# Rework of the seven-product feed-forward: sign convention, engines that build the forms, DRAM scratch holding ready-made forms, weight layout and tile tags

A Trainium2 kernel in Tile, reviewed for correctness before it was run.

## The reference

~~~python
import jax, jax.numpy as jnp
from jax import lax
import numpy as np
D_MODEL = 1024
BATCH = 1
SEQ = 1024
DEPTH = 2
DEC_BATCH = 1
DEC_SEQ = 64
PAST_LEN = 512
CHUNK = 64
N_EVEN = DEPTH - DEPTH // 2
N_ODD = DEPTH // 2
A_HEADS = 8
A_HEAD_DIM = D_MODEL // 16
A_WIDTH = A_HEADS * A_HEAD_DIM
A_BLOCK = 128
POOL_WINDOWS = (2, 4, 8, 16)
B_GROUPS = len(POOL_WINDOWS)
B_GROUP_DIM = D_MODEL // 8
B_WIDTH = B_GROUPS * B_GROUP_DIM
POOL_HIST = max(POOL_WINDOWS) - 1
C_WIDTH = D_MODEL // 2
C_KERNEL = 31
D_WIDTH = D_MODEL // 2
D_KERNEL = 3
EVEN_IN = 2 * A_WIDTH + B_WIDTH
ODD_IN = 2 * C_WIDTH + 3 * D_WIDTH
MIX_WIDTH = A_WIDTH + B_WIDTH
D_FF = 4 * D_MODEL
EPS = 1e-6
kernel_name = "hybrid_chunkmlp_pool_conformer_shortconv_step"
def rms_norm(x, g):
    xf = x.astype(jnp.float32)
    y = xf * lax.rsqrt(jnp.mean(xf * xf, axis=-1, keepdims=True) + EPS)
    return (y * g.astype(jnp.float32)).astype(x.dtype)
def layer_norm(x, g, b):
    xf = x.astype(jnp.float32)
    mu = jnp.mean(xf, axis=-1, keepdims=True)
    xc = xf - mu
    y = xc * lax.rsqrt(jnp.mean(xc * xc, axis=-1, keepdims=True) + EPS)
    return (y * g.astype(jnp.float32) + b.astype(jnp.float32)).astype(x.dtype)
def causal_dwconv(x_ext, w):
    c = w.shape[1]
    return lax.conv_general_dilated(
        x_ext, w[:, None, :].astype(x_ext.dtype), window_strides=(1,), padding="VALID",
        dimension_numbers=("NWC", "WIO", "NWC"), feature_group_count=c)
def chunk_gating(u, v, w_s, b_s):
    n, t = v.shape[0], v.shape[1]
    nb = -(-t // A_BLOCK)
    pad = nb * A_BLOCK - t
    vp = jnp.pad(v, ((0, 0), (0, pad), (0, 0), (0, 0))).reshape(n, nb, A_BLOCK, A_HEADS, A_HEAD_DIM)
    cidx = jnp.arange(A_BLOCK) // CHUNK
    mask = (cidx[None, :] <= cidx[:, None]).astype(w_s.dtype)
    mixed = jnp.einsum("hij,nbjhc->nbihc", w_s * mask[None], vp)
    mixed = mixed + b_s.T[None, None, :, :, None]
    mixed = mixed.reshape(n, nb * A_BLOCK, A_HEADS, A_HEAD_DIM)[:, :t]
    return u * mixed
def multiscale_pool(xb_ext, pos0):
    n, te, _ = xb_ext.shape
    t = te - POOL_HIST
    xf = xb_ext.astype(jnp.float32)
    csum = jnp.concatenate([jnp.zeros((n, 1, B_WIDTH), jnp.float32), jnp.cumsum(xf, axis=1)], axis=1)
    pos = pos0 + jnp.arange(t)
    outs = []
    for g, w in enumerate(POOL_WINDOWS):
        cg = csum[..., g * B_GROUP_DIM:(g + 1) * B_GROUP_DIM]
        end = cg[:, POOL_HIST + 1:POOL_HIST + 1 + t]
        start = cg[:, POOL_HIST + 1 - w:POOL_HIST + 1 - w + t]
        cnt = jnp.minimum(w, pos + 1).astype(jnp.float32)[None, :, None]
        outs.append((end - start) / cnt)
    return jnp.concatenate(outs, axis=-1) - xf[:, POOL_HIST:]
def even_mixer(h, pos0, hist_pool, w_in, w_out, a_w_s, a_b_s, a_ln_g, a_ln_b, b_pool_w, b_scale):
    n, t, _ = h.shape
    z = h @ w_in
    a = jax.nn.gelu(z[..., :2 * A_WIDTH])
    u = a[..., :A_WIDTH]
    v = layer_norm(a[..., A_WIDTH:], a_ln_g, a_ln_b)
    ya = chunk_gating(u.reshape(n, t, A_HEADS, A_HEAD_DIM), v.reshape(n, t, A_HEADS, A_HEAD_DIM),
                      a_w_s, a_b_s).reshape(n, t, A_WIDTH)
    xb_ext = jnp.concatenate([hist_pool.astype(z.dtype), z[..., 2 * A_WIDTH:]], axis=1)
    pooled = multiscale_pool(xb_ext, pos0).astype(h.dtype).reshape(n, t, B_GROUPS, B_GROUP_DIM)
    yb = jnp.einsum("ntgc,gcd->ntgd", pooled, b_pool_w).reshape(n, t, B_WIDTH) * b_scale
    y = jnp.concatenate([ya, yb], axis=-1) @ w_out
    return y, v, xb_ext[:, -POOL_HIST:]
def odd_mixer(h, hist_c, hist_d, w_in, w_out, c_conv_w, c_conv_b, c_ln_g, c_ln_b, d_conv_w):
    z = h @ w_in
    c_in = z[..., :C_WIDTH] * jax.nn.sigmoid(z[..., C_WIDTH:2 * C_WIDTH])
    c_ext = jnp.concatenate([hist_c.astype(z.dtype), c_in], axis=1)
    c = causal_dwconv(c_ext, c_conv_w) + c_conv_b
    c = jax.nn.silu(layer_norm(c, c_ln_g, c_ln_b))
    o = 2 * C_WIDTH
    gate_b = z[..., o:o + D_WIDTH]
    gate_c = z[..., o + D_WIDTH:o + 2 * D_WIDTH]
    xt = z[..., o + 2 * D_WIDTH:]
    d_ext = jnp.concatenate([hist_d.astype(z.dtype), gate_c * xt], axis=1)
    d = gate_b * causal_dwconv(d_ext, d_conv_w)
    y = jnp.concatenate([c, d], axis=-1) @ w_out
    return y, c_ext[:, -(C_KERNEL - 1):], d_ext[:, -(D_KERNEL - 1):]
def trunk(x, pos0, hist_pool, hist_c, hist_d, norm_mix_g, norm_ffn_g, final_norm_g,
          w_in_even, w_out_even, a_w_s, a_b_s, a_ln_g, a_ln_b, b_pool_w, b_scale,
          w_in_odd, w_out_odd, c_conv_w, c_conv_b, c_ln_g, c_ln_b, d_conv_w, w_ff1, w_ff2):
    vs, pools, cs, ds = [], [], [], []
    for layer in range(DEPTH):
        i = layer // 2
        h = rms_norm(x, norm_mix_g[layer])
        if layer % 2 == 0:
            y, v_rows, pool_rows = even_mixer(h, pos0, hist_pool[i], w_in_even[i], w_out_even[i],
                                              a_w_s[i], a_b_s[i], a_ln_g[i], a_ln_b[i],
                                              b_pool_w[i], b_scale[i])
            vs.append(v_rows)
            pools.append(pool_rows)
        else:
            y, c_rows, d_rows = odd_mixer(h, hist_c[i], hist_d[i], w_in_odd[i], w_out_odd[i],
                                          c_conv_w[i], c_conv_b[i], c_ln_g[i], c_ln_b[i], d_conv_w[i])
            cs.append(c_rows)
            ds.append(d_rows)
        x = x + y
        h = rms_norm(x, norm_ffn_g[layer])
        x = x + jnp.square(jax.nn.relu(h @ w_ff1[layer])) @ w_ff2[layer]
    return rms_norm(x, final_norm_g), jnp.stack(vs), jnp.stack(pools), jnp.stack(cs), jnp.stack(ds)
def setup_inputs(seed: int = 0) -> dict:
    key = jax.random.key(seed)
    ks = jax.random.split(key, 32)
    f32 = jnp.float32
    def nrm(k, shape, scale):
        return jax.random.normal(k, shape, f32) * scale
    return {
        "x_prompt": nrm(ks[0], (BATCH, SEQ, D_MODEL), 1.0),
        "x_sample": nrm(ks[1], (DEC_BATCH, DEC_SEQ, D_MODEL), 1.0),
        "state_pool": nrm(ks[2], (N_EVEN, DEC_BATCH, POOL_HIST, B_WIDTH), 1.0),
        "state_conv_c": nrm(ks[3], (N_ODD, DEC_BATCH, C_KERNEL - 1, C_WIDTH), 0.5),
        "state_conv_d": nrm(ks[4], (N_ODD, DEC_BATCH, D_KERNEL - 1, D_WIDTH), 1.0),
        "norm_mix_g": 1.0 + nrm(ks[5], (DEPTH, D_MODEL), 0.05),
        "norm_ffn_g": 1.0 + nrm(ks[6], (DEPTH, D_MODEL), 0.05),
        "final_norm_g": 1.0 + nrm(ks[7], (D_MODEL,), 0.05),
        "w_in_even": nrm(ks[8], (N_EVEN, D_MODEL, EVEN_IN), D_MODEL ** -0.5),
        "w_out_even": nrm(ks[9], (N_EVEN, MIX_WIDTH, D_MODEL), 0.5 * MIX_WIDTH ** -0.5),
        "a_w_s": nrm(ks[10], (N_EVEN, A_HEADS, A_BLOCK, A_BLOCK), A_BLOCK ** -0.5),
        "a_b_s": 1.0 + nrm(ks[11], (N_EVEN, A_HEADS, A_BLOCK), 0.05),
        "a_ln_g": 1.0 + nrm(ks[12], (N_EVEN, A_WIDTH), 0.05),
        "a_ln_b": nrm(ks[13], (N_EVEN, A_WIDTH), 0.02),
        "b_pool_w": nrm(ks[14], (N_EVEN, B_GROUPS, B_GROUP_DIM, B_GROUP_DIM), B_GROUP_DIM ** -0.5),
        "b_scale": 1.0 + nrm(ks[15], (N_EVEN, B_WIDTH), 0.1),
        "w_in_odd": nrm(ks[16], (N_ODD, D_MODEL, ODD_IN), D_MODEL ** -0.5),
        "w_out_odd": nrm(ks[17], (N_ODD, MIX_WIDTH, D_MODEL), 0.5 * MIX_WIDTH ** -0.5),
        "c_conv_w": nrm(ks[18], (N_ODD, C_KERNEL, C_WIDTH), C_KERNEL ** -0.5),
        "c_conv_b": nrm(ks[19], (N_ODD, C_WIDTH), 0.02),
        "c_ln_g": 1.0 + nrm(ks[20], (N_ODD, C_WIDTH), 0.05),
        "c_ln_b": nrm(ks[21], (N_ODD, C_WIDTH), 0.02),
        "d_conv_w": nrm(ks[22], (N_ODD, D_KERNEL, D_WIDTH), D_KERNEL ** -0.5),
        "w_ff1": nrm(ks[23], (DEPTH, D_MODEL, D_FF), D_MODEL ** -0.5),
        "w_ff2": nrm(ks[24], (DEPTH, D_FF, D_MODEL), 0.5 * D_FF ** -0.5),
    }
def reference(x_prompt, x_sample, state_pool, state_conv_c, state_conv_d,
              norm_mix_g, norm_ffn_g, final_norm_g,
              w_in_even, w_out_even, a_w_s, a_b_s, a_ln_g, a_ln_b, b_pool_w, b_scale,
              w_in_odd, w_out_odd, c_conv_w, c_conv_b, c_ln_g, c_ln_b, d_conv_w, w_ff1, w_ff2):
    nb = x_prompt.shape[0]
    dt = x_prompt.dtype
    zero_pool = jnp.zeros((N_EVEN, nb, POOL_HIST, B_WIDTH), dt)
    zero_c = jnp.zeros((N_ODD, nb, C_KERNEL - 1, C_WIDTH), dt)
    zero_d = jnp.zeros((N_ODD, nb, D_KERNEL - 1, D_WIDTH), dt)
    y_prompt, _, new_pool_p, new_conv_c_p, new_conv_d_p = trunk(
        x_prompt, 0, zero_pool, zero_c, zero_d, norm_mix_g, norm_ffn_g, final_norm_g,
        w_in_even, w_out_even, a_w_s, a_b_s, a_ln_g, a_ln_b, b_pool_w, b_scale,
        w_in_odd, w_out_odd, c_conv_w, c_conv_b, c_ln_g, c_ln_b, d_conv_w, w_ff1, w_ff2)
    y_sample, new_a_v_s, new_pool_s, new_conv_c_s, new_conv_d_s = trunk(
        x_sample, PAST_LEN, state_pool, state_conv_c, state_conv_d, norm_mix_g, norm_ffn_g, final_norm_g,
        w_in_even, w_out_even, a_w_s, a_b_s, a_ln_g, a_ln_b, b_pool_w, b_scale,
        w_in_odd, w_out_odd, c_conv_w, c_conv_b, c_ln_g, c_ln_b, d_conv_w, w_ff1, w_ff2)
    return (y_prompt, y_sample, new_pool_p, new_conv_c_p, new_conv_d_p,
            new_a_v_s, new_pool_s, new_conv_c_s, new_conv_d_s)
_drawn_inputs = setup_inputs
def setup_inputs(seed=0):
    import zlib
    import numpy as np
    out = dict(_drawn_inputs(seed))
    spreads = {}
    factors = {'a_b_s': 3.449, 'a_ln_b': 2.872, 'c_conv_b': 8.0, 'c_ln_g': 5.707, 'c_ln_b': 24.053}
    for name, (base, spread) in spreads.items():
        noise = np.random.default_rng([zlib.crc32(name.encode()), seed]).standard_normal(out[name].shape)
        drawn = base * np.exp(spread * noise) if base else spread * noise
        out[name] = __import__('jax').numpy.asarray(drawn.astype(out[name].dtype))
    for name, factor in factors.items():
        out[name] = (out[name] * factor).astype(out[name].dtype)
    return out
~~~

## The kernel before

This version passed the check below.

Parts that the change does not touch are left out, as marked.

~~~python
from contextlib import ExitStack, nullcontext
import numpy as np
import concourse.bacc as bacc
import concourse.bass as bass
import concourse.tile as tile
from concourse import mybir
from concourse._compat import with_exitstack
from concourse.bass_utils import run_bass_kernel_spmd
F32 = mybir.dt.float32
F32R = mybir.dt.float32r
AF = mybir.ActivationFunctionType
ALU = mybir.AluOpType
P = 128
D = 1024
SEQ = 1024
DEC = 64
T = SEQ + DEC
KT = D // P
DFF = 4096
EPS = 1e-6
CH = [(0, 364), (364, 726), (726, 1088)]
NQ = 272
NH = 2 * NQ
C4 = [(NQ * i, NQ * i + NQ) for i in range(4)]
CW = 512
HB, HC, HD = 15, 30, 2
O_G = 0
O_BS = O_G + 5 * KT
O_CB = O_BS + 4
O_LG = O_CB + 4
O_LB = O_LG + 4
O_CW = O_LB + 4
O_DW = O_CW + 4 * 31
O_COR = O_DW + 4 * 3
NPAR = O_COR + 4 * 16
# ... lines 36 to 45 left out
def encoder(ctx, tc, ins, outs):
    nc = tc.nc
    act, dve, gp, pe, dma = nc.scalar, nc.vector, nc.gpsimd, nc.tensor, nc.sync
    pool = ctx.enter_context(tc.tile_pool(name="sb", bufs=1))
    uid = [0]
    stage, opened = {}, {}
    def open_side(side):
# ... lines 53 to 55 left out
        p = es.enter_context(tc.tile_pool(name=f"{side}{uid[0]}", bufs=1, side=side, reuse_waits="tile"))
# ... lines 57 to 60 left out
    def open_psum(name, pairs):
# ... lines 62 to 65 left out
        stage["ps"] = es.enter_context(
            tc.tile_pool(name=f"ps{name}", bufs=1, space=bass.MemoryType.PSUM, reuse_waits="tile")
        )
    RIGHT = {"P1", "P2", "t", "raw", "FA", "vr", "sq", "RAW", "e", "cin", "dd", "wide", "yt"}
    LEFT = {"Q1", "Q2", "FB", "vl", "h", "cc"}
    def sb(shape, dt, tag, bufs):
        uid[0] += 1
        p = opened["right"][1] if tag in RIGHT else opened["left"][1] if tag in LEFT else pool
        return p.tile(shape, dt, tag=tag, bufs=bufs, name=f"{tag}_{uid[0]}")
# ... lines 75 to 82 left out
    def tmp():
        return sb([P, 392], F32, "t", 7)
    def vr(n=NH):
        return sb([P, n], F32, "vr", 4)
    def vl(n=NH):
        return sb([P, n], F32, "vl", 4)
    turn = [0]
    def vs():
        turn[0] += 1
        return vl() if turn[0] % 2 else vr()
    def square_tile(n=NH):
        return sb([P, n], F32, "sq", 1)
    def raw_tile(n):
        if state["form"]:
            return sb([P, n], F32, "RAW", 2)
        return sb([P, n], F32, "raw", 2)
    def xs(n=T, dt=F32):
        return sb([P, n], dt, "X", 8)
    def psum():
        uid[0] += 1
        return stage["ps"].tile([P, 512], F32, tag="ps", bufs=5, name=f"ps_{uid[0]}")
    def psum3():
        uid[0] += 1
        return stage["ps"].tile([P, 1536], F32, tag="ps3", bufs=1, name=f"ps3_{uid[0]}")
    def pair():
        uid[0] += 1
        return stage["ps"].tile([P, 2, 512], F32, tag="pp", bufs=stage["pairs"], name=f"pp_{uid[0]}")
# ... lines 110 to 120 left out
    def col(o):
        return par[:, o : o + 1]
    def split(hi, lo, src):
        act.activation(hi, src, AF.Copy)
        dve.tensor_tensor(lo, src, hi.bitcast(F32), ALU.subtract)
    queue = []
    state = {"made": 0, "form": False}
    begun = set()
    made = {}
    SLOTS = 6
    def wslot(name, shape):
        uid[0] += 1
        return pool.tile(shape, F32R, tag="W", bufs=SLOTS, name=f"{name}_{uid[0]}")
    def plan(key, src, kind):
        queue.append((key, src, kind))
    def unit(src):
        raw = raw_tile(1024)
        wd = src.shape[1]
        dma.dma_start(out=raw[:, :wd], in_=src)
        if wd == 512:
            w = wslot("W", [P, 2, 512])
            hi, lo = w[:, 0], w[:, 1]
        else:
            hi, lo = wslot("Wh", [P, 1024]), wslot("Wl", [P, 1024])
        split(hi[:, :wd], lo[:, :wd], raw[:, :wd])
        return hi, lo
    four = {}
    def form(key, src):
        f = key[-1]
        kind, get = src
        if f == 0:
            raw, e = raw_tile(2048), sb([P, 512], F32, "e", 1)
            n = get(raw)
            if kind == "f1":
                blk = [raw[:, 512 * i : 512 * i + 512] for i in range(4)]
                four["as"] = lambda t: t
                four["e"] = e
            else:
                r = raw.rearrange("p (k b c) -> p k b c", k=4, b=4)
                blk = [r[:, :n, i, :] for i in range(4)]
                four["as"] = lambda t, n=n: t[:, : n * P].rearrange("p (k c) -> p k c", k=n)
                four["e"] = four["as"](e)
            four["blk"], four["n"] = blk, n
        a11, a12, a21, a22 = four["blk"]
        e = four["e"]
        if f == 1:
            gp.tensor_tensor(e, a21, a22, ALU.add)
            gp.tensor_tensor(a21, a11, a21, ALU.subtract)
        if f == 2:
            gp.tensor_tensor(a11, e, a11, ALU.subtract)
        if f == 5:
            gp.tensor_tensor(a12, a12, a11, ALU.subtract)
        w = wslot("W", [P, 2, 512])
        split(four["as"](w[:, 0]), four["as"](w[:, 1]), (a11, e, a11, a12, a21, a12, a22)[f])
        return w
    def slots(src, kind):
        return 2 if kind == "w" and src.shape[1] == 1024 else 1
    def ahead(n):
        while state["made"] < len(queue):
            key, src, kind = queue[state["made"]]
            if kind == "stage":
                if key not in begun:
                    return
                state["made"] += 1
                continue
            if sum(s for s, _ in made.values()) + slots(src, kind) > n:
                return
            state["made"] += 1
            made[key] = (slots(src, kind), unit(src) if kind == "w" else form(key, src))
    def take(key, depth=4):
        while key not in made:
            n = len(made)
            ahead(sum(s for s, _ in made.values()) + 2)
            assert len(made) > n, key
        got = made.pop(key)[1]
        ahead(depth)
        return got
    def mm3(ps, pairs, first=True, last=True):
        n = len(pairs)
        for i, (lh, ll, rh, rl) in enumerate(pairs):
            s, e = first and i == 0, last and i == n - 1
            pe.matmul(ps, ll, rh, start=s, stop=False)
            pe.matmul(ps, lh, rl, start=False, stop=False)
# ... lines 204 to 213 left out
    def add_square(at, x, first, eng=dve):
        n = x.shape[1]
        if first:
            act.activation(at, x, AF.Square)
        else:
            sq = tmp()
            act.activation(sq[:, :n], x, AF.Square)
            eng.tensor_tensor(at, at, sq[:, :n], ALU.add)
    def rsqrt_of(ps, n, r):
        a = tmp()
        act.activation(r, ps[:, :n], AF.Abs_reciprocal_sqrt, bias=epst)
        dve.scalar_tensor_tensor(out=a[:, :n], in0=ps[:, :n], scalar=EPS, in1=r, op0=ALU.add, op1=ALU.mult)
        dve.scalar_tensor_tensor(out=a[:, :n], in0=a[:, :n], scalar=-0.5, in1=r, op0=ALU.mult, op1=ALU.mult)
        dve.scalar_tensor_tensor(out=r, in0=a[:, :n], scalar=1.5, in1=r, op0=ALU.add, op1=ALU.mult)
        return r
    def rms(a, b):
# ... lines 230 to 232 left out
    def gain(h, k, x, gi, a, b):
        g = col(O_G + gi * KT + k)
        hi, lo = h[0][k][:, a:b], h[1][k][:, a:b]
        act.activation(hi, x, AF.Copy, scale=g)
        dve.scalar_tensor_tensor(out=lo, in0=x, scalar=g, in1=hi.bitcast(F32), op0=ALU.mult, op1=ALU.subtract)
    def rms_half(c, t):
        ps = pair()
        a = c * NH
        r = acc[:, a : a + NH].rearrange("p (h t) -> p h t", h=2)
        for i in range(2):
            pe.matmul(ps[:, i, :NQ], ones, r[:, i], start=True, stop=True)
        ps, t = ps[:, :, :NQ], halves(t)
        act.activation(r, ps, AF.Abs_reciprocal_sqrt, bias=epst)
        dve.scalar_tensor_tensor(out=t, in0=ps, scalar=EPS, in1=r, op0=ALU.add, op1=ALU.mult)
        dve.scalar_tensor_tensor(out=t, in0=t, scalar=-0.5, in1=r, op0=ALU.mult, op1=ALU.mult)
        dve.scalar_tensor_tensor(out=r, in0=t, scalar=1.5, in1=r, op0=ALU.add, op1=ALU.mult)
        return acc[:, a : a + NH]
    def halves(t):
        return t.rearrange("p (h t) -> p h t", h=2)
    for g in (3, 2, 1, 0):
        plan(("b", g), ins["wb"][g], "w")
    for m in range(4):
        plan(("u", m), ins["wu"][m], "w")
    MS = [m for k in range(4) for m in (k, k + 4)]
    for m in MS:
        plan(("o0", m), ins["wo0"][m], "w")
    for m in MS:
        plan(("o0b", m), ins["wo0"][m][:, 512:], "w")
    for m in MS:
        plan(("o0a", m), ins["wo0"][m][:, :512], "w")
    STEPS1 = [(0, (0,)), (1, (0,)), (0, (1,)), (1, (1,))] + [(i, (0, 1)) for i in range(2, 16)]
    STEPS2 = [(2, 0, 2, (2,)), (3, 0, 3, (3,)), (1, 0, 1, ()), (0, 0, 4, (4,))]
    STEPS2 += [((w - 4) % 4, w - 4, w, (w,)) for w in range(5, 16)]
    STEPS2 = [(*s, (0, 1)) for s in STEPS2]
    STEPS2 += [(j, 12 + j, 16, (), (c,)) for c in (1, 0) for j in range(4)]
    def plan_ff(layer):
        plan(f"f{layer}", None, "stage")
        for s, (i, _) in enumerate(STEPS1):
            def get1(raw, i=i):
                dma.dma_start(out=raw, in_=ins[f"wf1_{layer}"][i])
                return 4
            for f in range(7):
                plan(("f1", layer, s, f), ("f1", get1), "form")
        for s, (j, a, b, _, _) in enumerate(STEPS2):
            def get2(raw, j=j, a=a, b=b):
                r = raw[:, : (b - a) * 512].rearrange("p (k e) -> p k e", e=512)
                dma.dma_start(out=r, in_=ins[f"wf2_{layer}"][j, a:b].rearrange("k p e -> p k e"))
                return b - a
            for f in range(7):
                plan(("f2", layer, s, f), ("f2", get2), "form")
    plan_ff(0)
    plan("m1", None, "stage")
    for j in range(4):
        plan(("cg", j), ins["wi1"][4 + j], "w")
        plan(("ca", j), ins["wi1"][j], "w")
    for j in range(4):
        plan(("dc", j), ins["wi1"][12 + j], "w")
        plan(("dx", j), ins["wi1"][16 + j], "w")
        plan(("db", j), ins["wi1"][8 + j], "w")
    for m in MS:
        plan(("o1d", m), ins["wo1d"][m], "w")
    for c in range(2):
        for m in MS:
            plan(("o1c", c, m), ins["wo1c"][m], "w")
    plan_ff(1)
    open_psum("m0", 0)
# ... lines 299 to 301 left out
    def load_piece(a, b, tiles, per):
        x0 = []
        for k0 in range(0, KT, per):
            n = min(per, KT - k0)
            t = tiles()[:, : n * (b - a)].rearrange("p (k t) -> p k t", k=n)
            dma.dma_start(out=t, in_=ins["xT"][k0 : k0 + n, :, a:b].rearrange("k p t -> p k t"))
            x0.append(t)
        return x0
    def gains(x0, a, b):
        for k, xk in enumerate(t[:, k] for t in x0 for k in range(t.shape[1])):
            gain(h, k, xk, 0, a, b)
    def squares(x0, a, b, eng=gp):
        for t in x0:
            act.activation(t, t, AF.Square)
        s = [t[:, k] for t in x0 for k in range(t.shape[1])]
        eng.tensor_tensor(acc[:, a:b], s[0], s[1], ALU.add)
        for xk in s[2:]:
            eng.tensor_tensor(acc[:, a:b], acc[:, a:b], xk, ALU.add)
    PIECES = [(0, 128), (128, 256), (256, 384), (384, 736), (736, T)]
    dma.dma_start(out=par, in_=ins["par"])
    wv, wvr = [], []
    for i in range(4):
        wvr.append(xs(1024))
        dma.dma_start(out=wvr[i], in_=ins["wv"][i])
        if i == 0:
            x0 = [load_piece(*PIECES[0], lambda: xs(1024), KT)]
    x0.append(load_piece(*PIECES[1], lambda: xs(1024), KT))
    x0.append(load_piece(*PIECES[2], lambda: xs(1024), KT))
    lnab = xs(1024)
    dma.dma_start(out=lnab, in_=ins["lnab"])
    x0.append(load_piece(*PIECES[3], lambda: q1(F32), 3))
    for i in range(4):
        wv.append((q2(n=1024), q2(n=1024)))
        split(*wv[i], wvr[i])
        if i == 0:
            gains(x0[0], *PIECES[0])
    squares(x0[0], *PIECES[0])
    vt = []
    vps = [None] * 9
    def v_product(t):
        ps = vps[t] = psum()
        o = min(t * P, T - P)
        pick = lambda hk: hk[:, o : o + P]
        mm3(
            ps,
# ... lines 347 to 353 left out
                for k in range(KT)
            ],
        )
    vrt = [None] * 9
    def v_ms(t):
        o = min(t * P, T - P)
        ms = psum()
        pe.matmul(ms[:, :1], acc[:, o : o + P], ones[:, :1], start=True, stop=True)
        rt = vrt[t] = sb([P, 1], F32, "rt", 4)
        dve.tensor_scalar(out=rt, in0=ms[:, :1], scalar1=EPS, scalar2=1.0, op0=ALU.add, op1=ALU.mult)
        gp.tensor_tensor(rt, rt, half, ALU.pow)
    def v_norms(t):
        ps, rt = vps[t], vrt[t]
        g = sb([P, 512], F32, "raw", 2)
        act.activation(g, ps, AF.Gelu_apprx_tanh, scale=rt)
        st = sb([P, 6], F32, "st", 2)
        dve.bn_stats(st, g)
        mv = sb([P, 2], F32, "mv", 2)
        dve.bn_aggr(mv, st)
        rs = sb([P, 1], F32, "rs", 2)
        gp.tensor_scalar(out=rs, in0=mv[:, 1:2], scalar1=EPS, scalar2=1.0, op0=ALU.add, op1=ALU.mult)
        gp.tensor_tensor(rs, rs, half, ALU.pow)
        dve.scalar_tensor_tensor(
            out=g, in0=g, scalar=mv[:, 0:1], in1=lnab[:, :512], op0=ALU.subtract, op1=ALU.mult
        )
        dve.scalar_tensor_tensor(out=g, in0=g, scalar=rs, in1=lnab[:, 512:], op0=ALU.mult, op1=ALU.add)
        if t == 8:
            dma.dma_start(out=outs["v_s"], in_=g[P - DEC :, :])
        vv = q1(F32R, 1024)
        split(vv[:, :512], vv[:, 512:], g)
        vt.append(vv)
    def gating(blks):
        j = DEC if blks[0] == 8 else P
        p3 = psum3()
        for hp in range(4):
            ps = p3[:, 512 * hp : 512 * hp + 512] if hp < 3 else psum()
            p4 = ps.rearrange("p (b h i) -> p b h i", b=2, h=2)
            for bi, blk in enumerate(blks):
                vh = vt[blk][P - j :, hp * P : (hp + 1) * P]
                vl = vt[blk][P - j :, 512 + hp * P : 512 + (hp + 1) * P]
                wh, wl = (w[:, 2 * hp : 2 * hp + 2, :] for w in ((wsh3, wsl3) if j == P else wss3))
                mm3(p4[:, bi, :, :j], [(vh, vl, wh, wl)])
            nb = len(blks)
            o = blks[0] * P
            for q in range(2):
                r = slice(64 * q, 64 * q + 64)
                dve.tensor_tensor(
                    mix[hp][r, o : o + nb * j].rearrange("p (b i) -> p b i", b=nb),
                    p4[r, :nb, q, :j],
                    bsb[r, hp * P : hp * P + j].unsqueeze(1).to_broadcast([64, nb, j]),
                    ALU.add,
                )
    v_product(0)
# ... lines 407 to 420 left out
    bsb = xs(512)
    dma.dma_start(out=bsb, in_=ins["bsb"])
    wsh, wsl = xs(1024, F32R), xs(1024, F32R)
    wsr = sb([P, 8, P], F32, "raw", 2)
    dma.dma_start(out=wsr, in_=ins["wsT"])
    wsh3 = wsh.rearrange("p (h i) -> p h i", h=8)
    wsl3 = wsl.rearrange("p (h i) -> p h i", h=8)
    x0.append(load_piece(*PIECES[4], lambda: q1(F32), 3))
    v_norms(2)
    gains(x0[4], *PIECES[4])
    dve.memset(wsr[64:128, :, 0:64], 0.0)
    split(wsh3, wsl3, wsr)
    v_product(4)
    v_ms(3)
# ... lines 435 to 465 left out
    NE = 2 * HB + T
    def pool_in(g):
# ... lines 468 to 483 left out
        for i in range(g + 1):
# ... lines 485 to 487 left out
            s, step = nx, 2 * step
        dve.tensor_tensor(s[:, HB : HB + 16], s[:, HB : HB + 16], par[:, O_COR + 16 * g : O_COR + 16 * g + 16], ALU.mult)
        pl = q1(F32)
        for o, e, n in segs(0, T, HB):
            dve.scalar_tensor_tensor(
                out=pl[:, o : o + n], in0=s[:, e : e + n], scalar=1.0 / step, in1=z[:, e : e + n],
                op0=ALU.mult, op1=ALU.subtract,
            )
        ph, pl2 = q1(), q1()
        split(ph, pl2, pl)
        return ph, pl2
    yb = [None] * 4
    def pool_out(g, pp):
        yb[g] = (q2(), q2())
        for c, (a, b) in enumerate(CH):
# ... lines 503 to 508 left out
            dve.scalar_tensor_tensor(
                out=lo, in0=ps[:, :n], scalar=col(O_BS + g), in1=hi.bitcast(F32), op0=ALU.mult, op1=ALU.subtract
            )
    parts = [None] * 4
    for g in (3, 2, 1, 0):
        parts[g] = pool_in(g)
        if g < 3:
            between.append(lambda g=g: pool_out(g + 1, parts[g + 1]))
    between.append(lambda: pool_out(0, parts[0]))
    ya = []
    def u_tile(m):
        w = take(("u", m))
        ya.append((q1(), q1()))
        for c, (a, b) in enumerate(CH):
            ps = psum()
            n = b - a
            mm3(ps[:, :n], unit_pairs(w, h, c, range(KT)))
            if between and c == 0:
                between.pop(0)()
            u = tmp()
            dve.tensor_tensor(u[:, :n], ps[:, :n], acc[:, a:b], ALU.mult)
            act.activation(u[:, :n], u[:, :n], AF.Gelu_apprx_tanh)
            dve.tensor_tensor(mix[m][:, a:b], mix[m][:, a:b], u[:, :n], ALU.mult)
            split(ya[m][0][:, a:b], ya[m][1][:, a:b], mix[m][:, a:b])
    for m in range(4):
        u_tile(m)
    x = []
    def load_x(src):
        x.clear()
        for m in range(KT):
            xm = xs()
            dma.dma_start(out=xm, in_=src[m])
            x.append(xm)
    beside = []
    def aside(n=1):
        for _ in range(n):
            if beside:
                beside.pop(0)()
    PLACE = [0, 1, 2, 3, 5, 4, 6]
    FF = {}
    def open_first():
        open_side("right")
        state["form"] = True
        for k in range(4):
            FF[0, k] = sb([P, 7, 2, NQ], F32R, "FA", 4)
    def open_second():
        open_side("left")
        vl()
        for k in (3, 2, 0, 1):
            FF[1, k] = sb([P, 7, 2, NQ], F32R, "FB", 4)
    def forms_of_x(layer, k, c):
        a = c * NH
        g = lambda k: col(O_G + (2 * layer + 1) * KT + k)
        b = []
        def put(f, n, src):
            t = FF[c, k][:, f : f + n]
            split(t[:, :, 0], t[:, :, 1], src)
        def gains_():
            for i in range(2):
                b.append(halves(vr()))
                act.activation(b[i], halves(x[k + 4 * i][:, a : a + NH]), AF.Copy, scale=g(k + 4 * i))
            b.extend([halves(vr()), halves(vr())])
        def first():
            y1, y2, u, w = b
            gp.tensor_tensor(u[:, 0], y1[:, 1], y1[:, 0], ALU.subtract)
            gp.tensor_tensor(w[:, 0], y2[:, 1], y1[:, 1], ALU.subtract)
            put(0, 1, y1[:, 0:1])
        def second():
            y1, y2, u, w = b
            gp.tensor_tensor(u[:, 1], y2[:, 1], u[:, 0], ALU.subtract)
            put(3, 2, y2)
        def third():
            y1, y2, u, w = b
            gp.tensor_tensor(w[:, 1], y2[:, 0], u[:, 1], ALU.subtract)
            put(1, 2, u)
        return [gains_, first, second, third, lambda: put(5, 2, b[3])]
    def add_out(m, c, w, t, ks):
        a = c * NH
        ps = pair()
        for i in range(2):
            o = a + i * NQ
            mm3(
                ps[:, i, :NQ],
                [
                    (
                        w[0][:, q * P : (q + 1) * P],
                        w[1][:, q * P : (q + 1) * P],
                        t[0][k][:, o : o + NQ],
                        t[1][k][:, o : o + NQ],
                    )
                    for q, k in ks
                ],
            )
        xm = halves(x[m][:, a : a + NH])
        dve.tensor_tensor(xm, xm, ps[:, :, :NQ], ALU.add)
    def add_squares(m, c):
        a = c * NH
        at, xm = acc[:, a : a + NH], x[m][:, a : a + NH]
        if m == 0:
            act.activation(at, xm, AF.Square)
        else:
            sq = square_tile()
            act.activation(sq, xm, AF.Square)
            gp.tensor_tensor(at, at, sq, ALU.add)
    def last_parts(layer, c, weights, t, ks):
        later = []
        for m in MS:
# ... lines 616 to 619 left out
            if m >= 4:
                (beside if c == 0 else later).extend(forms_of_x(layer, m - 4, c))
        aside(len(beside))
        beside.extend(later)
    load_x(ins["xT"])
    open_psum("f0", 4)
    open_first()
    begun.add("f0")
    mixed = [t[0] for t in ya + yb], [t[1] for t in ya + yb]
    last_parts(0, 0, lambda m: take(("o0", m)), mixed, [(k, k) for k in (4, 5, 6, 7, 0, 1, 2, 3)])
    for i, m in enumerate(MS):
        add_out(m, 1, take(("o0b", m), 5), mixed, [(k - 4, k) for k in range(4, 8)])
        if i == 1:
            rms_half(0, vr())
    last_parts(0, 1, lambda m: take(("o0a", m), 5), mixed, [(k, k) for k in range(4)])
    drp = ctx.enter_context(tc.tile_pool(name="dr", bufs=1, space=bass.MemoryType.DRAM))
    xd = [drp.tile([P, T], F32, tag=f"xd{m}", name=f"xd{m}") for m in range(KT)]
    def feed_forward(layer, done):
        open_second()
        hd = [drp.tile([4, P, NH], F32, tag=f"hd{layer}_{i}", name=f"hd{layer}_{i}") for i in range(16)]
        def products(key, cs, n, rows):
            bank = {}
            for f, (name, first) in enumerate(
                (("A", True), ("B", True), ("A", False), ("C", True), ("A", False), ("B", False), ("A", False))
            ):
                if first:
                    bank[name] = pair()
                w = take((*key, f), 5)
                for c in cs:
                    ps = bank[name][:, c, :NQ]
                    for q in range(n):
                        lh, ll = w[:, 0, q * P : q * P + P], w[:, 1, q * P : q * P + P]
                        t = FF[c, rows[q]][:, PLACE[f]]
                        hi, lo = t[:, 0], t[:, 1]
                        s, e = first and q == 0, q == n - 1
                        pe.matmul(ps, ll, hi, start=s, stop=False, skip_group_check=True)
                        pe.matmul(ps, lh, lo, start=False, stop=False, skip_group_check=True)
                        pe.matmul(ps, lh, hi, start=False, stop=e, skip_group_check=True)
                yield f, bank[name][:, cs[0] : cs[-1] + 1, :NQ]
                aside(2)
        class Hidden:
            def __init__(self, i):
                self.slot = i % 4
                b = {}
                for blk in (0, 1, 3, 2):
                    b[blk] = vs()
                    dma.dma_start(out=b[blk], in_=hd[i][blk])
                self.b = [b[blk] for blk in range(4)]
            def form(self, f):
                b11, b12, b21, b22 = self.b
                if f == 1:
                    gp.tensor_tensor(b11, b12, b11, ALU.subtract)
                    gp.tensor_tensor(b12, b22, b12, ALU.subtract)
                if f == 2:
                    gp.tensor_tensor(b11, b22, b11, ALU.subtract)
                if f == 6:
                    gp.tensor_tensor(b21, b21, b11, ALU.subtract)
                for c in range(2):
                    t = FF[c, self.slot][:, PLACE[f]]
                    split(t[:, 0], t[:, 1], (b11, b11, b11, b21, b12, b22, b21)[f][:, c * NQ : c * NQ + NQ])
        factor = acc.rearrange("p (c h t) -> p c h t", c=2, h=2)
        for s, (i, cs) in enumerate(STEPS1):
            last = Hidden(0) if s == len(STEPS1) - 1 else None
            if s == 2:
                aside(len(beside))
            z = {k: halves(vs()) for k in (0, 3, 1, 2)}
            for f, ps in products(("f1", layer, s), cs, 4, range(4)):
                v = {k: t[:, cs[0] : cs[-1] + 1] for k, t in z.items()}
                def square(k, src):
                    r = factor[:, cs[0] : cs[-1] + 1, k % 2]
                    dve.scalar_tensor_tensor(out=v[k], in0=src, scalar=0.0, in1=r, op0=ALU.max, op1=ALU.mult)
                    act.activation(v[k], v[k], AF.Square)
                    dst = hd[i][k].rearrange("p (h t) -> p h t", h=2)[:, cs[0] : cs[-1] + 1]
                    dma.dma_start(out=dst, in_=v[k])
                if f < 3:
                    act.activation(v[(0, 3, 1)[f]], ps, AF.Copy)
                elif f < 6:
                    k = (0, 3, 1)[f - 3]
                    dve.tensor_tensor(v[k], v[k], ps, ALU.add)
                    square(k, v[k])
                else:
                    square(2, ps)
                if s == 0 and f == 2:
                    rms_half(1, vs())
                if last:
                    last.form(f)
        nxt = [Hidden(1)]
        for f in range(7):
            nxt[0].form(f)
        xv = [t.rearrange("p (c h t) -> p c h t", c=2, h=2) for t in x]
        started = set()
        for s, (j, lo, hi, make, cs) in enumerate(STEPS2):
            nxt = [Hidden(i) for i in make]
            for f, ps in products(("f2", layer, s), cs, hi - lo, [k % 4 for k in range(lo, hi)]):
                m, h = ((j, 0), (j + 4, 1), (j, 1), (j, 0), (j + 4, 1), (j, 1), (j + 4, 0))[f]
                t = xv[m][:, cs[0] : cs[-1] + 1, h]
                dve.tensor_tensor(t, t, ps, ALU.add)
                if hi == 16 and f >= 3:
                    (c,) = cs
                    t, at = xv[m][:, c, h], factor[:, c, h]
                    if (c, h) not in started:
                        started.add((c, h))
                        act.activation(at, t, AF.Square)
                    else:
                        sq = square_tile(NQ)
                        act.activation(sq, t, AF.Square)
                        gp.tensor_tensor(at, at, sq, ALU.add)
                for n in nxt:
                    n.form(f)
            if hi == 16 and j == 0:
                begun.add(f"m{layer + 1}")
            if hi == 16 and j == 3:
                done(cs[0])
    h1 = [None, None]
    def norm1(c):
        a = c * NH
        t = vr if c == 1 else lambda: sb([P, NH], F32, "yt", 3)
        def one(k):
            y, xk = t(), x[k][:, a : a + NH]
            dma.dma_start(out=xd[k][:, a : a + NH], in_=xk)
            dve.scalar_tensor_tensor(
                out=y, in0=xk, scalar=col(O_G + 2 * KT + k), in1=acc[:, a : a + NH], op0=ALU.mult, op1=ALU.mult
            )
            split(h1[c][0][k], h1[c][1][k], y)
        return [lambda: rms_half(c, t())] + [lambda k=k: one(k) for k in MS]
    def after(c):
        if c == 1:
            open_side("left")
            for i in (0, 1):
                h1[1 - i] = [[sb([P, NH], F32R, "h", 32) for _ in range(KT)] for _ in range(2)]
            beside.extend([lambda: None] * 2)
        beside.extend(norm1(c))
    feed_forward(0, after)
    h = h1
    RP, RD, NP2 = (2.85, 1.65), (2.4, 1.65), 18
    NC = 2 * HC + T
    ND = 2 * HD + T
    NO = HC + T
    open_side("right")
    state["form"] = False
    cin = [sb([P, NC], F32, "cin", 4) for _ in range(4)]
    cv = [t[:, :T] for t in cin]
    dd = [tuple(sb([P, T], F32R, "dd", 8) for _ in range(2)) for _ in range(4)]
    wide = lambda: sb([P, NH], F32, "wide", 5)
    open_psum("m1", 2)
    on_dve, on_pool = [], []
# ... lines 766 to 768 left out
    def some(*rates):
        for i, q in enumerate((on_dve, on_pool)):
            credit[i] += rates[i]
            while credit[i] >= 1:
                credit[i] -= 1
                if q:
                    with tc.issue_after(last_on_act()) if q is on_pool else nullcontext():
                        q.pop(0)()
    def project(key, ps_of, rates, order=(1, 0), w=None):
        w = take(key) if w is None else w
        for c in order:
            ps = pair()
            for i in range(2):
                a = i * NQ
                mm3(
                    ps[:, i, :NQ],
                    [
                        (
# ... lines 787 to 970 left out
    for m in MS:
        w = take(("o1d", m))
        for c in range(2):
            add_out(m, c, w, dh, [(k, k) for k in range(4)])
            some(1.5, 0)
    while on_dve or on_pool:
        some(1, 1)
    open_psum("f1", 4)
    open_first()
    begun.add("f1")
    mixed = [t[0] for t in cc], [t[1] for t in cc]
    last_parts(1, 0, lambda m: take(("o1c", 0, m), 5), mixed, [(k, k) for k in range(4)])
    beside.extend([lambda: None] * 3 + [lambda: rms_half(0, vr())])
    last_parts(1, 1, lambda m: take(("o1c", 1, m), 5), mixed, [(k, k) for k in range(4)])
    def finish(c):
        a = c * NH
        t = vr if c == 1 else vs
        def scaled(k):
            xk = x[k][:, a : a + NH]
            act.activation(xk, xk, AF.Copy, scale=col(O_G + 4 * KT + k))
        def one(k):
            y = t()
            eng = gp if k in (4, 6) else dve
            eng.tensor_tensor(y, x[k][:, a : a + NH], acc[:, a : a + NH], ALU.mult)
            dma.dma_start(out=outs["yT"][k, :, a : a + NH], in_=y)
        return [lambda k=k: scaled(k) for k in MS] + [lambda: rms_half(c, t())] + [lambda k=k: one(k) for k in MS]
    feed_forward(1, lambda c: beside.extend(finish(c)))
    aside(len(beside))
    close_side("left")
    close_side("right")
    stage["exit"].close()
OUTS = {
# ... lines 1003 to 1011 left out
def lay_out(i):
# ... lines 1013 to 1015 left out
    xT = np.concatenate([i["x_prompt"][0], i["x_sample"][0]], axis=0).T
    out["xT"] = c(xT).reshape(KT, P, T)
    def by_m(w):
        k, m = w.shape
        return c(w.reshape(k // P, P, m // P, P).transpose(2, 1, 0, 3)).reshape(m // P, P, k)
    we = i["w_in_even"][0]
    out["wu"] = by_m(we[:, :512])
    out["wv"] = c(we[:, 512:1024].reshape(4, 2, P, 512).transpose(0, 2, 1, 3)).reshape(4, P, 1024)
    out["wb"] = by_m(we[:, 1024:])
    out["wo0"] = by_m(i["w_out_even"][0])
    out["wi1"] = by_m(i["w_in_odd"][0])
    wo1 = i["w_out_odd"][0]
    out["wo1c"] = by_m(wo1[:512])
    out["wo1d"] = by_m(wo1[512:])
    for l in range(2):
        out[f"wf1_{l}"] = c(by_m(i["w_ff1"][l]).reshape(16, 2, P, D).transpose(0, 2, 1, 3)).reshape(16, P, 2 * D)
        w2 = i["w_ff2"][l].reshape(16, 2, P, 2, 4, P)
        out[f"wf2_{l}"] = c(w2.transpose(4, 0, 2, 3, 1, 5)).reshape(4, 16, P, 512)
    out["wsT"] = c(i["a_w_s"][0].transpose(2, 0, 1))
    out["pw"] = c(i["b_pool_w"][0].transpose(1, 0, 2)).reshape(P, 512)
    bs = i["a_b_s"][0].reshape(4, 2, 1, P)
    out["bsb"] = c(np.broadcast_to(bs, (4, 2, 64, P)).transpose(1, 2, 0, 3)).reshape(P, 512)
    ln = np.concatenate([i["a_ln_g"][0], i["a_ln_b"][0]])
    out["lnab"] = c(np.broadcast_to(ln[None], (P, 1024)))
    out["spT"] = c(i["state_pool"][0, 0].T).reshape(4, P, HB)
    out["scT"] = c(i["state_conv_c"][0, 0].T).reshape(4, P, HC)
    out["sdT"] = c(i["state_conv_d"][0, 0].T).reshape(4, P, HD)
    def cols(v):
        return v.reshape(-1, P).T
    cor = np.zeros((4, 16), np.float32)
    for g in range(4):
        w = 2 ** (g + 1)
        cor[g] = w / np.minimum(w, np.arange(16) + 1)
    out["par"] = c(
        np.concatenate(
            [
                cols(i["norm_mix_g"][0]), cols(i["norm_ffn_g"][0]),
                cols(i["norm_mix_g"][1]), cols(i["norm_ffn_g"][1]), cols(i["final_norm_g"]),
                cols(i["b_scale"][0]), cols(i["c_conv_b"][0]), cols(i["c_ln_g"][0]), cols(i["c_ln_b"][0]),
                c(i["c_conv_w"][0].reshape(31, 4, P).transpose(2, 1, 0)).reshape(P, 124),
                c(i["d_conv_w"][0].reshape(3, 4, P).transpose(2, 1, 0)).reshape(P, 12),
                np.broadcast_to(cor.reshape(1, 64), (P, 64)).astype(np.float32),
            ],
            axis=1,
# ... lines 1060 to 1062 left out
def kernel(**inputs):
    arrays = lay_out(inputs)
    nc = bacc.Bacc("TRN2", target_bir_lowering=False, num_devices=1, dynamic_dma_scratch_size=1024)
    ins = {
        n: nc.dram_tensor(f"in_{n}", a.shape, mybir.dt.from_np(a.dtype), kind="ExternalInput").ap()
        for n, a in arrays.items()
    }
    outs = {n: nc.dram_tensor(f"out_{n}", s, F32, kind="ExternalOutput").ap() for n, s in OUTS.items()}
    with tile.TileContext(nc) as tc:
        encoder(tc, ins, outs)
    r = run_bass_kernel_spmd(nc, [{f"in_{n}": a for n, a in arrays.items()}], core_ids=[0]).results[0]
    got = {n: np.asarray(r[f"out_{n}"]) for n in OUTS}
    def rows(n):
        a = got[n]
        return np.ascontiguousarray(a.reshape(512, a.shape[2]).T)[None, None]
    y = got["yT"].reshape(D, T)
    return (
        np.ascontiguousarray(y[:, :SEQ].T)[None],
        np.ascontiguousarray(y[:, SEQ:].T)[None],
        rows("pool_p"),
        rows("cc_p"),
        rows("cd_p"),
        got["v_s"][None, None],
        rows("pool_s"),
        rows("cc_s"),
# ... lines 1088 to 1090 left out
~~~

## The change

The seven-product (Winograd) block multiplication in both feed-forward layers is re-signed so that every weight form is a running sum built with additions on the Vector engine. The second block row of each product then comes out negated, and its consumers take the minimum instead of the maximum, or subtract instead of adding. The seven activation forms of the hidden layer are computed once, in place, as each hidden tile is finished. They are stored in DRAM so that the second matrix multiplication only loads and splits them, and the host lays the weights out as four blocks in the order the forms want.

~~~diff
--- before.py
+++ after.py
@@ -144,35 +144,21 @@
             hi, lo = wslot("Wh", [P, 1024]), wslot("Wl", [P, 1024])
         split(hi[:, :wd], lo[:, :wd], raw[:, :wd])
         return hi, lo
     four = {}
-    def form(key, src):
+    def form(key, blocks):
         f = key[-1]
-        kind, get = src
+        n = blocks.shape[2]
         if f == 0:
-            raw, e = raw_tile(2048), sb([P, 512], F32, "e", 1)
-            n = get(raw)
-            if kind == "f1":
-                blk = [raw[:, 512 * i : 512 * i + 512] for i in range(4)]
-                four["as"] = lambda t: t
-                four["e"] = e
-            else:
-                r = raw.rearrange("p (k b c) -> p k b c", k=4, b=4)
-                blk = [r[:, :n, i, :] for i in range(4)]
-                four["as"] = lambda t, n=n: t[:, : n * P].rearrange("p (k c) -> p k c", k=n)
-                four["e"] = four["as"](e)
-            four["blk"], four["n"] = blk, n
-        a11, a12, a21, a22 = four["blk"]
-        e = four["e"]
-        if f == 1:
-            gp.tensor_tensor(e, a21, a22, ALU.add)
-            gp.tensor_tensor(a21, a11, a21, ALU.subtract)
-        if f == 2:
-            gp.tensor_tensor(a11, e, a11, ALU.subtract)
-        if f == 5:
-            gp.tensor_tensor(a12, a12, a11, ALU.subtract)
+            four["raw"], four["e"] = (sb([P, b, 512], F32, t, m)[:, :, :n] for b, t, m in ((4, "RAW", 2), (1, "e", 1)))
+            dma.dma_start(out=four["raw"], in_=blocks)
+        raw, e = four["raw"], four["e"]
+        a11, a12, a22, a21 = (raw[:, i : i + 1] for i in range(4))
+        into = {1: (e, a21, a22), 2: (e, e, a11), 4: (a11, a11, a21), 5: (e, e, a12)}.get(f)
+        if into is not None:
+            dve.tensor_tensor(*into, ALU.add)
         w = wslot("W", [P, 2, 512])
-        split(four["as"](w[:, 0]), four["as"](w[:, 1]), (a11, e, a11, a12, a21, a12, a22)[f])
+        split(w[:, 0:1, :n], w[:, 1:2, :n], (a11, e, e, a12, a11, e, a22)[f])
         return w
     def slots(src, kind):
         return 2 if kind == "w" and src.shape[1] == 1024 else 1
     def ahead(n):
@@ -267,20 +253,15 @@
     STEPS2 += [(j, 12 + j, 16, (), (c,)) for c in (1, 0) for j in range(4)]
     def plan_ff(layer):
         plan(f"f{layer}", None, "stage")
         for s, (i, _) in enumerate(STEPS1):
-            def get1(raw, i=i):
-                dma.dma_start(out=raw, in_=ins[f"wf1_{layer}"][i])
-                return 4
+            src = ins[f"wf1_{layer}"][i].rearrange("p (b c) -> p b c", b=4)
             for f in range(7):
-                plan(("f1", layer, s, f), ("f1", get1), "form")
+                plan(("f1", layer, s, f), src, "form")
         for s, (j, a, b, _, _) in enumerate(STEPS2):
-            def get2(raw, j=j, a=a, b=b):
-                r = raw[:, : (b - a) * 512].rearrange("p (k e) -> p k e", e=512)
-                dma.dma_start(out=r, in_=ins[f"wf2_{layer}"][j, a:b].rearrange("k p e -> p k e"))
-                return b - a
+            src = ins[f"wf2_{layer}"][j, :, :, a * P : b * P].rearrange("b p c -> p b c")
             for f in range(7):
-                plan(("f2", layer, s, f), ("f2", get2), "form")
+                plan(("f2", layer, s, f), src, "form")
     plan_ff(0)
     plan("m1", None, "stage")
     for j in range(4):
         plan(("cg", j), ins["wi1"][4 + j], "w")
@@ -365,13 +346,13 @@
     def v_norms(t):
         ps, rt = vps[t], vrt[t]
         g = sb([P, 512], F32, "raw", 2)
         act.activation(g, ps, AF.Gelu_apprx_tanh, scale=rt)
-        st = sb([P, 6], F32, "st", 2)
+        st = sb([P, 6], F32, "st", 1)
         dve.bn_stats(st, g)
         mv = sb([P, 2], F32, "mv", 2)
         dve.bn_aggr(mv, st)
-        rs = sb([P, 1], F32, "rs", 2)
+        rs = sb([P, 1], F32, "rs", 1)
         gp.tensor_scalar(out=rs, in0=mv[:, 1:2], scalar1=EPS, scalar2=1.0, op0=ALU.add, op1=ALU.mult)
         gp.tensor_tensor(rs, rs, half, ALU.pow)
         dve.scalar_tensor_tensor(
             out=g, in0=g, scalar=mv[:, 0:1], in1=lnab[:, :512], op0=ALU.subtract, op1=ALU.mult
@@ -555,8 +536,10 @@
         open_side("left")
         vl()
         for k in (3, 2, 0, 1):
             FF[1, k] = sb([P, 7, 2, NQ], F32R, "FB", 4)
+    def less(o, p, q):
+        dve.scalar_tensor_tensor(out=o, in0=p, scalar=-1.0, in1=q, op0=ALU.mult, op1=ALU.subtract)
     def forms_of_x(layer, k, c):
         a = c * NH
         g = lambda k: col(O_G + (2 * layer + 1) * KT + k)
         b = []
@@ -569,18 +552,18 @@
                 act.activation(b[i], halves(x[k + 4 * i][:, a : a + NH]), AF.Copy, scale=g(k + 4 * i))
             b.extend([halves(vr()), halves(vr())])
         def first():
             y1, y2, u, w = b
-            gp.tensor_tensor(u[:, 0], y1[:, 1], y1[:, 0], ALU.subtract)
-            gp.tensor_tensor(w[:, 0], y2[:, 1], y1[:, 1], ALU.subtract)
+            dve.tensor_tensor(u[:, 0], y1[:, 0], y1[:, 1], ALU.subtract)
+            dve.tensor_tensor(w[:, 0], y2[:, 1], y1[:, 1], ALU.subtract)
             put(0, 1, y1[:, 0:1])
         def second():
             y1, y2, u, w = b
-            gp.tensor_tensor(u[:, 1], y2[:, 1], u[:, 0], ALU.subtract)
+            less(u[:, 1], u[:, 0], y2[:, 1])
             put(3, 2, y2)
         def third():
             y1, y2, u, w = b
-            gp.tensor_tensor(w[:, 1], y2[:, 0], u[:, 1], ALU.subtract)
+            less(w[:, 1], u[:, 1], y2[:, 0])
             put(1, 2, u)
         return [gains_, first, second, third, lambda: put(5, 2, b[3])]
     def add_out(m, c, w, t, ks):
         a = c * NH
@@ -635,9 +618,9 @@
     drp = ctx.enter_context(tc.tile_pool(name="dr", bufs=1, space=bass.MemoryType.DRAM))
     xd = [drp.tile([P, T], F32, tag=f"xd{m}", name=f"xd{m}") for m in range(KT)]
     def feed_forward(layer, done):
         open_second()
-        hd = [drp.tile([4, P, NH], F32, tag=f"hd{layer}_{i}", name=f"hd{layer}_{i}") for i in range(16)]
+        hd = [drp.tile([7, P, NH], F32, tag=f"hd{layer}_{i}", name=f"hd{layer}_{i}") for i in range(16)]
         def products(key, cs, n, rows):
             bank = {}
             for f, (name, first) in enumerate(
                 (("A", True), ("B", True), ("A", False), ("C", True), ("A", False), ("B", False), ("A", False))
@@ -657,51 +640,57 @@
                         pe.matmul(ps, lh, hi, start=False, stop=e, skip_group_check=True)
                 yield f, bank[name][:, cs[0] : cs[-1] + 1, :NQ]
                 aside(2)
         class Hidden:
-            def __init__(self, i):
-                self.slot = i % 4
-                b = {}
-                for blk in (0, 1, 3, 2):
-                    b[blk] = vs()
-                    dma.dma_start(out=b[blk], in_=hd[i][blk])
-                self.b = [b[blk] for blk in range(4)]
+            def __init__(self, i, buffer=vs):
+                self.i, self.buffer = i, buffer
             def form(self, f):
-                b11, b12, b21, b22 = self.b
-                if f == 1:
-                    gp.tensor_tensor(b11, b12, b11, ALU.subtract)
-                    gp.tensor_tensor(b12, b22, b12, ALU.subtract)
-                if f == 2:
-                    gp.tensor_tensor(b11, b22, b11, ALU.subtract)
-                if f == 6:
-                    gp.tensor_tensor(b21, b21, b11, ALU.subtract)
+                t = self.buffer()
+                dma.dma_start(out=t, in_=hd[self.i][f])
                 for c in range(2):
-                    t = FF[c, self.slot][:, PLACE[f]]
-                    split(t[:, 0], t[:, 1], (b11, b11, b11, b21, b12, b22, b21)[f][:, c * NQ : c * NQ + NQ])
+                    to = FF[c, self.i % 4][:, PLACE[f]]
+                    split(to[:, 0], to[:, 1], t[:, c * NQ : c * NQ + NQ])
         factor = acc.rearrange("p (c h t) -> p c h t", c=2, h=2)
         for s, (i, cs) in enumerate(STEPS1):
-            last = Hidden(0) if s == len(STEPS1) - 1 else None
+            last = Hidden(0, vr) if s == len(STEPS1) - 1 else None
             if s == 2:
                 aside(len(beside))
-            z = {k: halves(vs()) for k in (0, 3, 1, 2)}
+            z = {k: halves(vl() if last or s < 2 else vs()) for k in (0, 3, 1, 2)}
             for f, ps in products(("f1", layer, s), cs, 4, range(4)):
                 v = {k: t[:, cs[0] : cs[-1] + 1] for k, t in z.items()}
+                def keep(g, k):
+                    dst = hd[i][g].rearrange("p (h t) -> p h t", h=2)[:, cs[0] : cs[-1] + 1]
+                    dma.dma_start(out=dst, in_=v[k])
                 def square(k, src):
                     r = factor[:, cs[0] : cs[-1] + 1, k % 2]
-                    dve.scalar_tensor_tensor(out=v[k], in0=src, scalar=0.0, in1=r, op0=ALU.max, op1=ALU.mult)
+                    op = ALU.max if k < 2 else ALU.min
+                    dve.scalar_tensor_tensor(out=v[k], in0=src, scalar=0.0, in1=r, op0=op, op1=ALU.mult)
                     act.activation(v[k], v[k], AF.Square)
-                    dst = hd[i][k].rearrange("p (h t) -> p h t", h=2)[:, cs[0] : cs[-1] + 1]
-                    dma.dma_start(out=dst, in_=v[k])
                 if f < 3:
                     act.activation(v[(0, 3, 1)[f]], ps, AF.Copy)
                 elif f < 6:
                     k = (0, 3, 1)[f - 3]
                     dve.tensor_tensor(v[k], v[k], ps, ALU.add)
                     square(k, v[k])
                 else:
                     square(2, ps)
-                if s == 0 and f == 2:
-                    rms_half(1, vs())
+                if f == 3:
+                    keep(0, 0)
+                if f == 4:
+                    keep(5, 3)
+                if f == 5:
+                    dve.tensor_tensor(v[0], v[0], v[1], ALU.subtract)
+                    keep(1, 0)
+                    dve.tensor_tensor(v[1], v[3], v[1], ALU.subtract)
+                    keep(4, 1)
+                if f == 6:
+                    keep(3, 2)
+                    less(v[3], v[0], v[3])
+                    keep(2, 3)
+                    less(v[2], v[3], v[2])
+                    keep(6, 2)
+                if s == 1 and f == 1:
+                    rms_half(1, square_tile())
                 if last:
                     last.form(f)
         nxt = [Hidden(1)]
         for f in range(7):
@@ -712,9 +701,9 @@
             nxt = [Hidden(i) for i in make]
             for f, ps in products(("f2", layer, s), cs, hi - lo, [k % 4 for k in range(lo, hi)]):
                 m, h = ((j, 0), (j + 4, 1), (j, 1), (j, 0), (j + 4, 1), (j, 1), (j + 4, 0))[f]
                 t = xv[m][:, cs[0] : cs[-1] + 1, h]
-                dve.tensor_tensor(t, t, ps, ALU.add)
+                dve.tensor_tensor(t, t, ps, ALU.subtract if f in (1, 4, 6) else ALU.add)
                 if hi == 16 and f >= 3:
                     (c,) = cs
                     t, at = xv[m][:, c, h], factor[:, c, h]
                     if (c, h) not in started:
@@ -1027,11 +1016,12 @@
     wo1 = i["w_out_odd"][0]
     out["wo1c"] = by_m(wo1[:512])
     out["wo1d"] = by_m(wo1[512:])
     for l in range(2):
-        out[f"wf1_{l}"] = c(by_m(i["w_ff1"][l]).reshape(16, 2, P, D).transpose(0, 2, 1, 3)).reshape(16, P, 2 * D)
-        w2 = i["w_ff2"][l].reshape(16, 2, P, 2, 4, P)
-        out[f"wf2_{l}"] = c(w2.transpose(4, 0, 2, 3, 1, 5)).reshape(4, 16, P, 512)
+        w1 = i["w_ff1"][l].reshape(2, 4, P, 16, 2, P).transpose(3, 2, 4, 0, 1, 5).reshape(16, P, 4, 512)
+        out[f"wf1_{l}"] = c(w1[:, :, [0, 1, 3, 2]]).reshape(16, P, 2 * D)
+        w2 = i["w_ff2"][l].reshape(16, 2, P, 2, 4, P).transpose(4, 3, 1, 2, 0, 5).reshape(4, 4, P, 16 * P)
+        out[f"wf2_{l}"] = c(w2[:, [0, 1, 3, 2]])
     out["wsT"] = c(i["a_w_s"][0].transpose(2, 0, 1))
     out["pw"] = c(i["b_pool_w"][0].transpose(1, 0, 2)).reshape(P, 512)
     bs = i["a_b_s"][0].reshape(4, 2, 1, P)
     out["bsb"] = c(np.broadcast_to(bs, (4, 2, 64, P)).transpose(1, 2, 0, 3)).reshape(P, 512)
~~~

## The check

The check is the build for the chip, then a run in the instruction-level simulator with its race detector on. The run must end, and the outputs must be finite and agree with the reference within bounds. The ways it can end:

A. it passes
B. a data race: two accesses to the same memory (SBUF, PSUM or DRAM) that nothing orders, a PSUM bank conflict among them
C. a semaphore race: a wait that different increments can meet, or an increment or clear that is not ordered with a wait and can change what the wait sees
D. deadlock or hang: instructions wait on each other for ever, whether the build finds the cycle, the simulator stops, or the run times out
E. NaN or inf turns up in an output or on the way
F. wrong values: finite, but they differ from the reference by more than the check allows
G. a read of memory that was never written or still holds another tile's data, or an access out of bounds
H. the build refuses the kernel: no space, an operand or instruction that the hardware rules do not allow, or a check of the builder such as low-precision accumulation
I. the chip stops the program with an error

## The review, before the run

**Algebra of the weight forms (largest risk).** `into` gives f1: e = a21+a22, f2: e = a11+a21+a22, f4: a11+a21, f5: e = a11+a12+a21+a22. f0, f3 and f6 use a11, a12 and a22.
- These are Winograd's forms for the matrix whose second block row is negated: S1* = -e1, S2* = -e2, S3* = a11+a21, S4* = a12-S2*.
- The matching activation forms are B11, -T1 = B11-B12, -T2, B21, T3 = B22-B12, B22 and T2-B21.
- C11 and C12 come out true; C21 and C22 come out negated.
- a11 is overwritten at f4, after e has absorbed it at f2, so f5 is still right.

**`less`.** It computes -p-q. In `forms_of_x`, u0 = B11-B12, u1 = -u0-B22 = -T2, and w1 = -u1-B21 = T2-B21. `PLACE` puts T3 in slot 5 and B22 in slot 4, which matches `put(3, 2, y2)` and `put(5, 2, b[3])`.

**Hidden forms.** The keeps write g = 0 (f3), 5 (f4), 1 and 4 (f5), 3, 2 and 6 (f6), so all seven are stored.
- At f5, v0 becomes B11-B12 before v1 becomes B22-B12, and both read the squared v1.
- At f6, B21 is stored first, then v3 = -T2, then v2 = T2-B21.
- Blocks 2 and 3 use `ALU.min`. The factor is positive, so the square equals that of the relu.
- The second multiplication subtracts for f in (1, 4, 6), exactly the products that go to m = j+4.

**Layouts.** `wf1` has block = 2·(output half)+(k half), with columns k4·128+c. `wf2` is (j, block, p, i·128+c). Both are permuted by [0,1,3,2] and unpacked as `a11, a12, a22, a21`. The slice `a * P : b * P` has n = 128·(b-a) ≤ 512, and the matmuls read only those columns of `w`, so nothing unwritten is read.

**DRAM scratch.** `hd` has 7 planes. Tiles 0 and 1 are written in column halves by steps 0 to 3, the others whole. The first reload is `Hidden(0, vr)` in step 17, the last, after step 2 completed tile 0. Tile orders these through the DRAM tile. The Trainium skill's DMA page says queue order alone does not order a load behind a store; no such reliance exists here.

**In-place reuse behind DMAs.** `keep(0, 0)` reads v0 and f5 overwrites it; `keep(5, 3)` reads v3 and f6 overwrites it. Both are tracked write-after-read pairs on the same tile.

**Slots.**
- Steps 0 and 1 take 4 `vl` of 4 for z, all dead by the end of f6.
- Meanwhile `forms_of_x` takes 4 `vr` of 4. The next k starts only after the previous `put(5, 2, ...)`.
- Steps 2 to 16 hold 2+2. Step 17 holds 4 `vl`, with one `vr` per reloaded form.
- Each later `Hidden.form` holds one tile. After the left side closes for c = 1, `make` is empty, so no `vs()` follows.
- `e` (1) and `RAW` (2) are consumed in form order. `st` and `rs` at one buffer only serialise successive `v_norms` calls.

**Norm of the second half.** `rms_half(1, square_tile())` moved to s = 1, f = 1. Its factor is first read in step 2, f3. `sq` has one buffer, free since `add_squares`, and already has NH columns.

**PSUM.** Three pairs per step plus one for the norm fit the four pairs. Each Vector instruction still has one PSUM tensor input, as the Trainium skill's PSUM page requires. Start flags per bank are unchanged.

**Space.** RAW is still 8 KiB per slot and `e` 2 KiB; no SBUF tag grew and two shrank.

**Numerics.** The forms have the same magnitudes as before, computed in fp32 and split into high and low as before.

**Least trust.** The sign bookkeeping at f5/f6 with the in-place z tiles, and the tight `vr` count while `beside` drains. Both close when traced.

Chances: A 0.88, B 0.02, C 0.01, D 0.03, E 0.005, F 0.03, G 0.01, H 0.01, I 0.005.

Forecast: A

## The result

The version passed the check. It also gave the right result on a Trainium2 chip.

## Which parts matter

Each of these was run through the same check:

- the change without its part at lines 148 to 282 (from `def form(key, src):`) of the kernel before: was refused by the build ("AssertionError: in_.size() = 524288, out.size() = 131072 in_.shape = (128, 2, 2048), out.shape = (128, 2, 512) /   line 196, in take: ahead(depth) /   line 189, in ahead: made[key] = (slots(src, kind), unit(src) if kind == "w" else form(key, src))")
- the change without its part at lines 369 to 373 (from `st = sb([P, 6], F32, "st", 2)`) of the kernel before: passed the check

## Why

**The re-signing closes at both ends.** With the second block row of the weights negated, the Winograd sums satisfy S1* = -(a21+a22), S2* = -(a11+a21+a22), S3* = a11+a21 and S4* = a12+a11+a21+a22. These are what `into = {1: (e, a21, a22), 2: (e, e, a11), 4: (a11, a11, a21), 5: (e, e, a12)}` builds, apart from the sign of the first two. The activation side supplies that sign: slots 1 and 2 hold B11-B12 and -T2, where T1 = B12-B11 and T2 = B22-T1. The last product becomes a22·(T2-B21).

The results for blocks 2 and 3 are therefore negated. In the first multiplication `op = ALU.max if k < 2 else ALU.min` is followed by a square, which removes the sign. In the second, `ALU.subtract if f in (1, 4, 6)` covers exactly the three entries of the target tuple that name `j + 4`. Leaving out one of those numbers, or keeping `ALU.max` for block 3, would give finite wrong values (not run).

**The order of in-place updates keeps the hidden forms right.** `keep(0, 0)` at f = 3 and `keep(5, 3)` at f = 4 send B11 and B22 to DRAM before either tile is changed. At f = 5, v0 becomes v0-v1 before v1 becomes v3-v1. At f = 6, B21 is kept first, then `less(v[3], v[0], v[3])` gives T1-B22 = -T2, and `less(v[2], v[3], v[2])` gives T2-B21. Swapping the two subtractions at f = 5 would feed T3 into the T1 form (not run). The overwrites of v0 at f = 5 and of v3 and v2 at f = 6 each follow a DMA that reads the same tile, and Tile tracks that pair; B12 in v1 is read only by Vector instructions before its overwrite.

**The stores to `hd` precede its loads in code order.** `STEPS1` handles hidden tile 0 in steps 0 and 2, one column half each. `Hidden(0, vr)` loads it in the last step. Tile's dependency between the store and the load gives the order; the DMA queue would not.

**Device code and host layout move together.** The host orders the blocks `[0, 1, 3, 2]`, and `form` unpacks them as `a11, a12, a22, a21`. The run without the part at lines 148 to 282 was refused: `in_.shape = (128, 2, 2048), out.shape = (128, 2, 512)`. That is the old `get2` with a = 0, b = 2, the first entry of `STEPS2`, slicing the new block axis instead of the tile axis. The old `get1` would still have matched the shape of `wf1`, so there only values could show a mismatch (not run).

**Slots.** In steps 0 and 1, z takes the four `vl` buffers, because `forms_of_x` holds up to four `vr` buffers. The norm of the second half takes no `vs()` tile and runs as `rms_half(1, square_tile())` at s = 1, f = 1. Its factor is first read in step 2 at f = 3, the first step with cs = (1,) that squares. A step's three `pair()` tiles and the norm's one fit the four `pp` buffers.

**The smaller `st` and `rs` tags.** The run without this part also passed, so the reduction is not needed for correctness or for the kernel to fit.

**Not settled.** No run isolates the sign changes, the move of `rms_half` or the new choice of buffers for z. That the signs must match is read from the code; that the move of `rms_half` or the choice of buffers is necessary is not shown.

## On a chip

A simulator pass leaves open whether the order of stores to `hd` and later loads from it also holds on silicon, where the Trainium skill's page "DMA: Bandwidth & Descriptors" says that sharing a queue does not make a later DMA see what an earlier one wrote, and that waiting for the full completion semaphore does. Here the chip run gave the right result, so nothing shown remains in doubt for that run.

## The review in hindsight

The forecast was right. The deciding step was the algebra: the review matched each entry of `into` to a Winograd sum, derived that "C11 and C12 come out true; C21 and C22 come out negated", and then checked that the subtractions at f in (1, 4, 6) are "exactly the products that go to m = j+4". The trace of f5 and f6 with z updated in place closed the other place where a sign or an old value could slip.

The layout step also matched the evidence. It derived `wf2` as (j, block, p, i·128+c), and the run with the old reader left in place failed on that new axis order. It judged that one buffer each for `st` and `rs` only serialises successive calls; a run with two buffers each passing as well is consistent with that.

There is no real flaw in the steps that carried the forecast.

## What to carry to other kernels

When a block algorithm is re-signed, write out every form with its sign on both operands, and then check that each consumer of a negated block undoes the sign exactly once. When forms are built in place, list for each one the last read of the old value, and confirm that it comes earlier in code order and that something (Tile's tracking here, a semaphore wait elsewhere) holds the overwrite until that read has finished. Check the host layout and the device slicing as one change: here a mismatch on one weight was caught by a shape assertion, but a permuted block order with equal shapes would not be.
